# A change to a kernel

A Trainium2 kernel in raw Bass. Each change is traced through the code before it is run; then its result is given, and at the end why.

## The inputs

From the reference program:

~~~python
D_MODEL = 1024
BATCH = 1
SEQ = 512
DEPTH = 2
D_MIX = D_MODEL
GROUP = D_MIX // 4
HEAD_DIM = 64
N_HEADS = GROUP // HEAD_DIM
D_IN = 10 * GROUP
CONV_WIDTH = 31
RET_CHUNK = 128
RET_ROT_THETA = 10000.0
MOBA_BLOCK = 256
MOBA_TOPK = 3
MOBA_QCHUNK = 64
ROPE_THETA = 500000.0
ROT_DIM = HEAD_DIM // 4
POOL_WINDOWS = (2, 4, 8, 16)
POOL_GROUP = GROUP // len(POOL_WINDOWS)
D_FF = -(-8 * D_MODEL // (3 * 256)) * 256
NEG = -1e30
kernel_name = "hybrid_parallel_conv_ret_moba_pool"
_drawn_inputs = setup_inputs
def setup_inputs(seed: int = 0) -> dict:
    key = jax.random.key(seed)
    ks = jax.random.split(key, 24)
    f32 = jnp.float32
    nrm = lambda k, shp, sc: jax.random.normal(k, shp, f32) * sc
    L = DEPTH
    return {
        "x": nrm(ks[0], (BATCH, SEQ, D_MODEL), 1.0),
        "attn_pre_g": 1.0 + nrm(ks[1], (L, D_MODEL), 0.05),
        "w_in": nrm(ks[2], (L, D_MODEL, D_IN), D_MODEL ** -0.5),
        "conv_w": nrm(ks[3], (L, CONV_WIDTH, GROUP), CONV_WIDTH ** -0.5),
        "conv_b": nrm(ks[4], (L, GROUP), 0.02),
        "conv_ln_g": 1.0 + nrm(ks[5], (L, GROUP), 0.05),
        "conv_ln_b": nrm(ks[6], (L, GROUP), 0.02),
        "ret_gn_g": 1.0 + nrm(ks[7], (L, GROUP), 0.05),
        "ret_gn_b": nrm(ks[8], (L, GROUP), 0.02),
        "pool_w": nrm(ks[9], (L, len(POOL_WINDOWS), POOL_GROUP, POOL_GROUP), POOL_GROUP ** -0.5),
        "pool_b": nrm(ks[10], (L, GROUP), 0.02),
        "pool_scale": 1.0 + nrm(ks[11], (L, GROUP), 0.1),
        "w_out": nrm(ks[12], (L, D_MIX, D_MODEL), D_MIX ** -0.5),
        "attn_post_g": 1.0 + nrm(ks[13], (L, D_MODEL), 0.05),
        "ffn_pre_g": 1.0 + nrm(ks[14], (L, D_MODEL), 0.05),
        "w_gate": nrm(ks[15], (L, D_MODEL, D_FF), D_MODEL ** -0.5),
        "w_up": nrm(ks[16], (L, D_MODEL, D_FF), D_MODEL ** -0.5),
        "w_down": nrm(ks[17], (L, D_FF, D_MODEL), D_FF ** -0.5),
        "ffn_post_g": 1.0 + nrm(ks[18], (L, D_MODEL), 0.05),
    }
def setup_inputs(seed=0):
    import zlib
    import numpy as np
    out = dict(_drawn_inputs(seed))
    spreads = {}
    factors = {'conv_ln_b': 4.734, 'ret_gn_b': 5.349, 'pool_b': 2.938}
    for name, (base, spread) in spreads.items():
        noise = np.random.default_rng([zlib.crc32(name.encode()), seed]).standard_normal(out[name].shape)
        drawn = base * np.exp(spread * noise) if base else spread * noise
        out[name] = __import__('jax').numpy.asarray(drawn.astype(out[name].dtype))
    for name, factor in factors.items():
        out[name] = (out[name] * factor).astype(out[name].dtype)
    return out
~~~

## The kernel

This version passes the check below. Parts that the changes do not touch are left out, as marked.

~~~python
import math
from contextlib import ExitStack
import concourse.bass as bass
from concourse import mybir
F32 = mybir.dt.float32
F16 = mybir.dt.float16
BF16 = mybir.dt.bfloat16
I32 = mybir.dt.int32
ALU = mybir.AluOpType
ACT = mybir.ActivationFunctionType
AX_X = mybir.AxisListType.X
P = 128
DM = 1024
S = 512
L = 2
KT = DM // P
HALF = S // 2
NT = S // P
G = DM // 4
HD = 64
NH = G // HD
CW = 31
FF = 2816
FT = FF // P
WINDOWS = (2, 4, 8, 16)
SLOT = 2048
PARTS = 4
RAW = SLOT // PARTS
NRAW = 4
RING = 8
W_SCALE = 1024.0
A_SCALE = 32.0
UNSCALE = 1.0 / (W_SCALE * A_SCALE)
RSQRT_MAGIC = float(0x5F3759DF)
RS = -8192.0
RN = -1024.0 / 27.0
CONV_A, CONV_G, MQ, MK, MV, RQ, RK, RV, POOL, RG = range(10)
# ... lines 38 to 40 left out
N_IN, N_OUT, N_GU, N_DN = 10, 4, FT, FT // 2
# ... lines 42 to 44 left out
SLOTS = DN0 + N_DN
GU_HEAD = 4
DN_TAIL = 4
HALVES = ((0, 1), (2, 3))
TILES = (0, 1, 2, 3)
# ... lines 50 to 64 left out
PAIR = (0, 2, 6, 4)
# ... lines 66 to 68 left out
for slot, tiles in UNITS:
# ... lines 70 to 89 left out
AT = [dict(AT0) for _ in range(L)]
PAR = {}
PAR_COLS = 0
for name, cols in (("cw", 2 * CW), ("cb", 2),
                   ("lng", 2), ("lnb", 2), ("gng", 2), ("gnb", 2), ("pb", 2), ("ps", 2)):
# ... lines 95 to 100 left out
for name, _, cols, _ in PARX_FROM:
    PARX[name] = PARX_COLS
    PARX_COLS += cols
CST = {}
CST_COLS = 0
for name, cols in (("ident", P), ("tri", P), ("ident16", P // 2),
                   ("neg16", P // 2), ("rqc", NT * NH * 32), ("rqs", NT * NH * 32),
                   ("rkc", NT * NH * 32), ("rks", NT * NH * 32), ("mc", NT * NH * 8), ("ms", NT * NH * 8),
                   ("adj", 2 * 16)):
    CST[name] = CST_COLS
    CST_COLS += cols
def trunk_program(nc, x, weights, params, gains, pool_w, consts, out):
    with ExitStack() as ctx:
        def sb(name, shape, dt=F32):
            return ctx.enter_context(nc.sbuf_tensor(name, shape, dt))
        def sem(name):
            return ctx.enter_context(nc.semaphore(name))
        xs = sb("xs", [P, NT, DM])
# ... lines 119 to 121 left out
        gbc = sb("gbc", [P, 2, DM])
        sink = sb("sink", [P, DM], BF16)
        gt = sb("gt", [P, 2, HALF])[:, :, :]
        raw = sb("raw", [P, NRAW, RAW])
        ring = sb("ring", [P, RING, 2, SLOT], F16)
        U = sb("U", [P, FT * S])
# ... lines 128 to 133 left out
        ps = ctx.enter_context(nc.psum_tensor("ps", [P, 8 * 512], F32))
        bank = [ps[:, 512 * i:512 * (i + 1)] for i in range(8)]
        def C(name):
            at = CST[name]
# ... lines 138 to 141 left out
        fT = U[:, :].bitcast(F16).rearrange("p (h f t) -> p h f t", h=2, f=FT)
        def carve(buf, sizes):
            at, got = 0, []
# ... lines 145 to 150 left out
        ycat = ycat_w.bitcast(F16).rearrange("p (h k t) -> p h k t", h=2, k=KT)
        ubuf = ubuf_w.rearrange("p (c t) -> p c t", c=2)
# ... lines 153 to 178 left out
        state = state_w.rearrange("p (c e) -> p c e", c=2)
# ... lines 180 to 183 left out
        (rsx, rst, rsy, nmr, nms, sums, rinv, bst, mvr, cst_st, cmv, ssq, nv, ny, nh) = carve(
            small, [10, 10, 10, 10, 8, 8, 8, 48, 16, 12, 4, 8, 8, 8, 4])
# ... lines 186 to 189 left out
        def tok(t):
            return slice(P * t, P * (t + 1))
# ... lines 192 to 202 left out
        gain_in = [sem(f"gain_in{b}") for b in range(2)]
        consts_in = sem("consts_in")
        params_in = sem("params_in")
        maps_in = sem("maps_in")
        x_in = [sem(f"x_in{t}") for t in range(NT)]
        hi_split = sem("hi_split")
        lo_split = sem("lo_split")
        unit_done = sem("unit_done")
        mqT_sb = sem("mqT_sb")
        dve_tick = sem("dve_tick")
        setup_done = sem("setup_done")
        y_sq = sem("y_sq")
        x_upd = sem("x_upd")
# ... lines 216 to 269 left out
        mY_ps = sem("mY_ps")
        moba_hi = sem("moba_hi")
        moba_y = sem("moba_y")
        sil_done = sem("sil_done")
# ... lines 274 to 279 stand in the diff
            return l * NU + UNIT_AT[(slot, 2 * s + 1)] + 1
        def tile_no(l, slot, t):
            return l * NU + UNIT_AT[(slot, t)] + 1
        def slot_free(n):
            return l_of(n) * NU + LAST_OF[n % SLOTS] + 1
        def l_of(n):
            return n // SLOTS
        def hs(l, s):
            return 2 * l + s + 1
        def ts(l, t):
            return NT * l + t + 1
        def ths(l, t, h):
            return NH * (NT * l + t) + h + 1
# ... lines 293 to 302 left out
        def yno(kind, l, t):
            return NT * (2 * l + (kind == "fpost")) + t
# ... lines 305 to 310 left out
        def _(sp):
            def gain_load(g, l):
                sp.dma_start(gbc[:, g % 2, :], gains[l, g, :, :]).then_inc(gain_in[g % 2], 16)
            for t in range(2):
                sp.dma_start(xs[:, t, :], x[tok(t), :]).then_inc(x_in[t], 16)
            gain_load(1, 0)
            sp.dma_start(ident, consts[:, 0:P]).then_inc(ident_in, 16)
            for n in range(PARTS * L * SLOTS):
                l, at = n // (PARTS * SLOTS), n % (PARTS * SLOTS)
                if n == PARTS:
                    sp.dma_start(par[:, :, :], params).then_inc(params_in, 16)
                if n >= NRAW:
                    sp.wait_ge(lo_split, n - NRAW + 1)
                sp.dma_start(raw[:, n % NRAW, :], weights[n, :, :]).then_inc(
                    raw_in[n % NRAW], 16)
                if n == 2 * PARTS - 1:
                    for t in range(2, NT):
                        sp.dma_start(xs[:, t, :], x[tok(t), :]).then_inc(x_in[t], 16)
                if n == 3 * PARTS - 1:
                    sp.dma_start(cst[:, P:], consts[:, P:]).then_inc(consts_in, 16)
                    sp.wait_ge(dve_tick, 1)
                    for i in range(L):
                        for g in range(4):
                            r = slice(HD * (g % 2), HD * (g % 2) + HD)
                            sp.dma_start(bd[r, i, g // 2, r], pool_w[i, g, :, :]).then_inc(maps_in, 16)
                if at == PARTS * (GU0 + 3) - 1:
                    sp.wait_ge(mPT_ps, ths(l, NT - 1, NH - 1))
                    gain_load(0, l)
                    sp.wait_ge(mPV, ths(l, NT - 1, NH - 1))
                    gain_load(3, l)
                if at == PARTS * (GU0 + 20) - 1:
                    sp.wait_ge(x_upd, yno("post", l, NT - 1) + 1)
                    gain_load(2, l)
# ... lines 344 to 353 stand in the diff
            pool.wait_ge(params_in, 16)
            for l in range(L):
                for name, source, cols, scale in PARX_FROM:
                    nc.gpsimd.tensor_scalar(parx[:, l, PARX[name]:PARX[name] + cols],
                                            par[:, l, PAR[source]:PAR[source] + cols], scale, 1.0, ALU.mult,
                                            ALU.mult).then_inc(setup_done, 1)
            for l in range(L):
                cw = par[:, l, PAR["cw"]:PAR["cw"] + 2 * CW]
                nc.gpsimd.tensor_scalar(cw, cw, 0.5 * UNSCALE, 1.0, ALU.mult, ALU.mult).then_inc(setup_done, 1)
            pool.wait_ge(setup_done, SCALED)
            for l in range(L):
                pbs = parx[:, l, PARX["pbs"]:PARX["pbs"] + 2]
                nc.gpsimd.tensor_tensor(pbs, pbs, par[:, l, PAR["ps"]:PAR["ps"] + 2],
                                        ALU.mult).then_inc(setup_done, 1)
        @block.tensor
        def _(pe):
            mm = nc.tensor.matmul
            freed_by = [None] * 8
            def take(b, sem, value):
                if freed_by[b] is not None:
                    pe.wait_ge(*freed_by[b])
                freed_by[b] = (sem, value)
            def split3(dst, w, a, first, last, weights_still, **kw):
                for i, (pw, pa) in enumerate(((0, 0), (0, 1), (1, 0))):
                    st, mv_ = (w[pw], a[pa]) if weights_still else (a[pa], w[pw])
                    ins = mm(dst, st, mv_, start=first and i == 0, stop=last and i == 2, **kw)
                return ins
            def transpose(dst, src):
                return nc.tensor.transpose(dst, src, ident)
            def last_read(l, slot, s):
                if slot >= GU0:
                    return f_sb, fno(l, slot - GU0, 2 * s)
                return {CONV_A: (hb_sb, hs(l, s)), CONV_G: (glu_th, hs(l, s)), RQ: (rot_done, 2 * hs(l, s) - 1),
                        RK: (rot_done, 2 * hs(l, s)), RV: (rv_sb, hs(l, s)), POOL: (pool_u, hs(l, s)),
                        MQ: (mq_sb, hs(l, s)), MK: (mk_sb, hs(l, s)), MV: (mv_sb, hs(l, s)),
                        RG: (ret_g, hs(l, s))}[slot]
# ... lines 390 to 395 stand in the diff
                w = [ring[:, (l * SLOTS + slot) % RING, p, :].rearrange(
                    "p (k n) -> p k n", k=KT if wide else 2) for p in range(2)]
                pre = {0: "pre", GU0: "fpre"}.get(slot)
                if pre:
                    pe.wait_ge(h_lo, xno(pre, l, tiles[-1]) + 1)
                if slot < OUT0:
                    b = unit_bank(slot, s)
# ... lines 403 to 409 stand in the diff
                                cols, rows = slice(P * c, P * (c + 1)), half(s)
                            last = split3(b256(b)[:, c, :], [w[0][:, k, cols], w[1][:, k, cols]],
                                          [hT[:, 0, k, rows], hT[:, 1, k, rows]],
                                          k == 0, k == KT - 1, slot not in TOKEN_MAJOR)
                elif wide:
                    f = slot - GU0
                    dst = gu_tiles(f, tiles)
                    for b in ([unit_bank(slot, s)] if len(tiles) == 2 else [2 * (f % 2), 2 * (f % 2) + 1]):
# ... lines 418 to 424 stand in the diff
                                          k == 0, k == KT - 1, True)
                else:
                    kind, n = ("post", slot - OUT0) if slot < GU0 else ("fpost", slot - DN0)
                    if kind == "post" and t % 2 == 0:
                        pe.wait_ge((moba_y, conv_y, ret_y, pool_y)[n], hs(l, s))
# ... lines 430 to 446 stand in the diff
                pe.wait_ge(xn_sb, n + 1)
                for b in (PAIR[t], PAIR[t] + 1):
                    take(b, h_lo, n + 1)
                for k in range(KT):
                    last = transpose(b128(PAIR[t] + k // 4)[:, k % 4, :], xn[t % 2][:, P * k:P * (k + 1)])
                last.then_inc(hT_ps, 1)
            def rows_of(h):
                return slice(HD * (h % 2), HD * (h % 2) + HD)
            def ret_T(l, t):
                pe.wait_ge(rot_done, 2 * hs(l, t // 2))
                take(4, retT_sb, ts(l, t))
                for q in range(2):
                    for c in range(2):
                        last = transpose(b128(4)[:, 2 * q + c, :], qk[:, q, t % 2, P * c:P * (c + 1)])
                last.then_inc(retT_ps, 1)
            def ret_S(l, t):
# ... lines 463 to 465 left out
                for h in range(NH):
                    r = rows_of(h)
                    last = mm(b128((6, 4)[h % 2])[:, h // 2, :], rT[r, 2 + h // 2, :], rT[r, h // 2, :],
                              start=True, stop=True)
                last.then_inc(retS_ps, 1)
            def ret_O(l, t):
                pe.wait_ge(retS_sb, 2 * ts(l, t))
                pe.wait_ge(rv_sb, hs(l, t // 2))
                if t:
                    pe.wait_ge(state_sb, (NT - 1) * l + t)
                take(5, retO_sb, ts(l, t))
                o = bank[5][:, 0:NH * HD].rearrange("p (h e) -> p h e", h=NH)
                for c in range(2):
                    for h in (2 * c, 2 * c + 1):
                        last = mm(o[:, h, :], sm[:, h, :], rv[:, t, HD * h:HD * (h + 1)], start=h == 0,
                                  stop=t == 0 and h == NH - 1, skip_group_check=True)
                    if t:
                        last = mm(bank[5][:, P * c:P * (c + 1)], rT[:, c, :], state[:, c, :], start=False,
                                  stop=c == 1, skip_group_check=True)
                if t < NT - 1:
                    take(6, state_sb, (NT - 1) * l + t + 1)
                    for c in range(2):
                        pc = slice(P * c, P * (c + 1))
                        last = mm(b128(6)[:, c, :], qk[:, 1, t % 2, pc], rv[:, t, pc], start=True, stop=True)
                last.then_inc(retO_ps, 1)
            def to_channels(b, src, done):
                for c in range(2):
                    for t in range(2):
                        last = transpose(b256(b)[:, c, tok(t)], src[:, t, P * c:P * (c + 1)])
                last.then_inc(done, 1)
# ... lines 496 to 499 left out
            def conv_T(l, s):
                pe.wait_ge(conv_sb, hs(l, s))
                take(5, convN_sb, 2 * hs(l, s))
                for t in range(2):
                    for c in range(2):
                        last = transpose(b256(5)[:, t, P * c:P * (c + 1)], cacc[:, c, tok(t)])
                last.then_inc(convT_ps, 1)
# ... lines 507 to 510 left out
            def pool_Y(l, s):
                pe.wait_ge(pool_sb, hs(l, s))
                pe.wait_ge(maps_in, 16 * 4 * L)
                take(6, pool_y32, 2 * hs(l, s))
                for c in range(2):
                    last = mm(b256(6)[:, c, :], bd[:, l, c, :], pooled[:, c, :], start=True, stop=True)
                last.then_inc(poolY_ps, 1)
            def moba_T(l, t):
                pe.wait_ge(mrot, hs(l, t // 2))
                take(4, mkT_sb, ts(l, t))
                for q in range(2):
                    for c in range(2):
                        last = transpose(b128(4)[:, 2 * q + c, :], mqk[:, q, t % 2, P * c:P * (c + 1)])
                last.then_inc(mT_ps, 1)
            def moba_S(l, t, h0):
                if h0 == 0:
                    pe.wait_ge(consts_in, 16)
# ... lines 528 to 537 left out
            def moba_PT(l, t, h):
                pe.wait_ge(mP, ths(l, t, h))
                take(5, mPT_sb, ths(l, t, h))
                for j in range(t + 1):
                    last = transpose(b128(5)[:, j, :], pr[:, h % 2, tok(j)])
                last.then_inc(mPT_ps, 1)
            def moba_O(l, t, h):
# ... lines 545 to 548 left out
                for j in range(t + 1):
                    last = mm(bank[7][:, HD * h:HD * (h + 1)], pT[:, h % 2, j, :],
                              mv[:, j, HD * h:HD * (h + 1)], start=j == 0, stop=j == t)
                last.then_inc(mPV, 1)
# ... lines 553 to 556 left out
            def moba_stage(l, s, k):
# ... lines 558 to 563 left out
                if k >= 2:
                    moba_O(l, *th_of(k - 2, 0))
                    moba_O(l, *th_of(k - 2, 1))
                if 1 <= k <= 4:
# ... lines 568 to 574 stand in the diff
                        if at == AT[l]["ret_T", t]: ret_T(l, t)
                        if at == AT[l]["ret_S", t]: ret_S(l, t)
                        if at == AT[l]["ret_O", t]: ret_O(l, t)
                    if at == AT[l]["ret_Y", s]: ret_Y(l, s)
                    if at == AT[l]["conv_T", s]: conv_T(l, s)
                    if at == AT[l]["conv_Y", s]: conv_Y(l, s)
                    if at == AT[l]["pool_Y", s]: pool_Y(l, s)
                    for i in range(2):
                        if at == AT[l]["moba_T", 2 * s + i]: moba_T(l, 2 * s + i)
                    for k in range(6):
                        if at == AT[l]["moba_stage", 6 * s + k]: moba_stage(l, s, k)
                    if at == AT[l]["moba_Y", s]: moba_Y(l, s)
                for t in TILES:
                    if at == AT[l]["fpre_T", t]: h_T("fpre", l, t)
                if l + 1 < L:
# ... lines 590 to 596 stand in the diff
                    unit(l, i, lambda part: small_products(l, TICK0[i] + part))
        @block.scalar
        def _(act):
            A = nc.scalar.activation
# ... lines 601 to 606 stand in the diff
                    act.wait_ge(y_sq, n)
# ... lines 608 to 613 stand in the diff
                    act.wait_ge(x_upd, yno(*(("post", l) if kind == "fpre" else ("fpost", l - 1)), t) + 1)
# ... lines 615 to 620 stand in the diff
            def hi_of(src, ready, kt, l, s, scale, done):
                act.wait_ge(ready, hs(l, s) * (2 if ready is pool_y32 else 1))
                copy(ycat[:, 0, kt:kt + 2, half(s)], src, scale).then_inc(done, 1)
            th_read, ybuf_read = [], []
# ... lines 625 to 632 left out
            def glu_tanh(l, s):
                act.wait_ge(unit_done, unit_no(l, CONV_G, s))
                th_free((hb_sb, hs(l, s)))
                A(th, b256(unit_bank(CONV_G, s)), ACT.Tanh, scale=0.5 * UNSCALE).then_inc(glu_th, 1)
            def rg_tanh(l, s):
                act.wait_ge(unit_done, unit_no(l, RG, s))
                th_free((ret_g, hs(l, s)))
                A(th, b256(unit_bank(RG, s)), ACT.Tanh, scale=0.5 * UNSCALE).then_inc(rg_th, 1)
# ... lines 641 to 675 left out
            def from_unit(l, slot, s, dst, done):
                act.wait_ge(unit_done, unit_no(l, slot, s))
                copy(dst, b256(unit_bank(slot, s)), UNSCALE).then_inc(done, 1)
# ... lines 679 to 683 left out
            def ret_O_copy(l, t):
# ... lines 685 to 687 left out
                copy(osb[:, t % 2, :], bank[5][:, 0:G]).then_inc(retO_sb, 1)
            def moba_in(l, s, q):
                slot, done = ((MQ, mq_sb), (MK, mk_sb))[q]
                act.wait_ge(unit_done, unit_no(l, slot, s))
                if l or s:
                    act.wait_ge(mT_ps, ts(l, 2 * s) - 1)
                copy(mqk[:, q, :, :], b256(unit_bank(slot, s)),
                     UNSCALE * (HD ** -0.5 if q == 0 else 1.0)).then_inc(done, 1)
            def m_T_copy(l, t):
# ... lines 697 to 699 left out
                if l:
                    act.wait_ge(mS_ps, ths(l - 1, NT - 1, NH - 1))
                copy(mqT[:, t % 2, :, :], b128(4)[:, 0:2, :]).then_inc(mqT_sb, 1)
                copy(mkT[:, :, tok(t)], b128(4)[:, 2:4, :]).then_inc(mkT_sb, 1)
            def m_exp(l, t, h):
# ... lines 705 to 712 left out
                A(pr[:, h % 2, 0:w], bank[(4, 6)[h % 2]][:, 0:w], ACT.Exp, bias=nms[:, c:c + 1],
                  accum_out=sums[:, c:c + 1]).then_inc(mP, 1)
# ... lines 715 to 730 left out
            def silu(l, f, tiles):
                n = fno(l, f, tiles[0])
                act.wait_ge(unit_done, tile_no(l, GU0 + f, tiles[0]))
                if n > 2:
                    act.wait_ge(f_sb, n - 2)
                A(sil[:, n % 2, 0:P * len(tiles)], gu_tiles(f, tiles)[0], ACT.Silu,
                  scale=UNSCALE).then_inc(sil_done, 1)
            def hidden_hi(l, f, tiles):
                n = fno(l, f, tiles[0])
                act.wait_ge(f_sb, n)
                copy(fT[:, 0, f, span(tiles)], fbuf[:, n % 2, 0:P * len(tiles)]).then_inc(f_hi, 1)
            def hidden_steps(l, i0, i1):
                for i in range(i0, i1):
# ... lines 744 to 747 left out
                    if 3 in tiles:
                        split_hi(l * SLOTS + GU0 + f + RING)
            def split_hi(*slots):
                for n in slots:
                    if n >= L * SLOTS:
                        continue
                    if n >= RING:
                        act.wait_ge(unit_done, slot_free(n - RING))
                    for part in range(PARTS):
                        i = PARTS * n + part
                        act.wait_ge(raw_in[i % NRAW], 16 * (i // NRAW + 1))
                        copy(ring[:, n % RING, 0, raw_part(part)], raw[:, i % NRAW, :], W_SCALE).then_inc(hi_split, 1)
            square_x("pre", 0, 0)
            square_x("pre", 0, 1)
# ... lines 762 to 787 stand in the diff
                moba_in(l, 0, 1)
                split_hi(z + 7)
                m_T_copy(l, 0)
                m_T_copy(l, 1)
                glu_tanh(l, 1)
                m_stage(l, 0, 0)
                split_hi(z + 8)
                m_stage(l, 0, 1)
                split_hi(z + 9)
                moba_in(l, 1, 0)
                split_hi(z + 10)
                moba_in(l, 1, 1)
                split_hi(z + 11)
# ... lines 801 to 849 left out
                split_hi(z + 17)
                square_y("post", l, 0)
                square_x("fpre", l, 0)
                square_y("post", l, 1)
                h_hi_of("fpre", l, 0)
                square_x("fpre", l, 1)
                square_y("post", l, 2)
                h_hi_of("fpre", l, 1)
                square_x("fpre", l, 2)
                split_hi(z + 18)
                square_y("post", l, 3)
                split_hi(z + 19)
                h_hi_of("fpre", l, 2)
                square_x("fpre", l, 3)
                hidden_steps(l, 0, 1)
                split_hi(z + 20)
                h_hi_of("fpre", l, 3)
                split_hi(z + 21)
# ... lines 868 to 883 stand in the diff
            ticks = [0]
            def tick(ins):
                ins.then_inc(dve_tick, 1)
                ticks[0] += 1
                return ticks[0]
            def after(n=None):
                dve.wait_ge(dve_tick, ticks[0] if n is None else n)
            def rsqrt(cols, fill=None):
                xx, tt, yy = rsx[:, cols], rst[:, cols], rsy[:, cols]
                after()
                tick(V.tensor_scalar(yy.bitcast(I32), xx.bitcast(I32), -0.5, RSQRT_MAGIC, ALU.mult, ALU.add))
                for step, c in enumerate((-3.0, -12.0, -768.0)):
# ... lines 896 to 898 left out
                    after(n)
                    if cols.stop - cols.start == 2:
                        for i in (cols.start, cols.start + 1):
                            n = tick(V.tensor_scalar(rst[:, i:i + 1], rsy[:, i:i + 1], rsy[:, i:i + 1],
                                                     rsx[:, i:i + 1], ALU.mult, ALU.mult))
                    else:
# ... lines 905 to 907 left out
                        after(n)
                        n = tick(V.tensor_tensor(tt, tt, xx, ALU.mult))
                    if fill:
                        fill()
                    after(n)
                    ins = V.scalar_tensor_tensor(out=yy, in0=tt, scalar=c, in1=yy, op0=ALU.add, op1=ALU.mult)
                    if step < 2:
                        tick(ins)
                return ins
            def split_lo(*slots):
                for slot in slots:
                    if slot >= L * SLOTS:
                        continue
                    for part in range(PARTS):
                        n = PARTS * slot + part
                        dve.wait_ge(hi_split, n + 1)
# ... lines 924 to 933 stand in the diff
                tick(V.tensor_scalar(h, y, y, v, ALU.mult, ALU.mult))
                after()
                tick(V.scalar_tensor_tensor(out=h, in0=h, scalar=-10.0 / 3.0, in1=h, op0=ALU.add, op1=ALU.mult))
                after()
                tick(V.scalar_tensor_tensor(out=y, in0=h, scalar=5.0, in1=y, op0=ALU.add, op1=ALU.mult))
                after()
                tick(V.tensor_scalar(h, y, y, v, ALU.mult, ALU.mult))
                after()
                tick(V.scalar_tensor_tensor(out=y, in0=h, scalar=-64.0 / 3.0, in1=y, op0=ALU.add, op1=ALU.mult))
# ... lines 943 to 948 stand in the diff
                    dve.wait_ge(gain_in[0], 16 * (2 * l + (1 if kind == "post" else 2)))
                tick(V.scalar_tensor_tensor(out=pair(t), in0=pair(t), scalar=r, in1=gbc[:, 0, :], op0=ALU.mult,
                                            op1=ALU.mult))
# ... lines 952 to 958 stand in the diff
                    dve.wait_ge(gain_in[1], 16 * (2 * l + (1 if kind == "pre" else 2)))
                if n > 1:
                    dve.wait_ge(hT_ps, n - 1)
                if kind == "fpre" and t == 1:
                    dve.wait_ge(convT_ps, hs(l, 1))
                    dve.wait_ge(mY_ps, hs(l, 1))
# ... lines 965 to 970 stand in the diff
                                       op1=ALU.subtract).then_inc(h_lo, 1)
            def lo_of(src, ready, kt, l, s, scale, done):
                dve.wait_ge(ready, hs(l, s))
                V.scalar_tensor_tensor(out=ycat[:, 1, kt:kt + 2, half(s)], in0=src, scalar=scale,
                                       in1=ycat[:, 0, kt:kt + 2, half(s)], op0=ALU.mult,
                                       op1=ALU.subtract).then_inc(done, 1)
            def glu(l, s):
                dve.wait_ge(unit_done, unit_no(l, CONV_A, s))
                dve.wait_ge(glu_th, hs(l, s))
                at = CW - 1 + HALF * s
                V.scalar_tensor_tensor(out=hbuf[:, :, at:at + HALF], in0=th, scalar=1.0,
                                       in1=b256(unit_bank(CONV_A, s)), op0=ALU.add,
                                       op1=ALU.mult).then_inc(hb_sb, 1)
            tap_tick = [0, 0]
            taps_done = {}
            def conv(l, s, n):
                if (l, s) not in taps_done:
# ... lines 988 to 991 left out
                    if s == 0:
                        dve.wait_ge(hT_ps, xno("pre", l, NT - 1) + 1)
                for i in range(taps_done[(l, s)], min(taps_done[(l, s)] + n, 2 * CW)):
                    k, c = i // 2, i % 2
                    src = hbuf[:, c, HALF * s + k:HALF * s + k + HALF]
# ... lines 997 to 999 left out
                    else:
                        after(tap_tick[c])
                        ins = V.scalar_tensor_tensor(out=cacc[:, c, :], in0=src, scalar=w,
# ... lines 1003 to 1035 left out
            def rotate(out_, u, cos, sin, n, w):
# ... lines 1037 to 1043 left out
                tick(V.tensor_tensor(mb[:, :, 1, :], u[:, :, 0, :], sin, ALU.mult))
                after()
                return V.tensor_tensor(out_, ma, mb, ALU.add)
# ... lines 1047 to 1049 left out
            def ret_rotate(l, s, q):
                slot = (RQ, RK)[q]
                dve.wait_ge(unit_done, unit_no(l, slot, s))
                if l or s:
                    dve.wait_ge(retO_ps, ts(l, 2 * s) - 1)
                u = bank[unit_bank(slot, s)][:, :].rearrange("p (a h d) -> p a h d", h=2, d=32)
                dst = qk[:, q, :, :].rearrange("p t (a h d) -> p (t a) h d", h=2, d=32)
                rotate(dst, u, table(("rqc", "rkc")[q], s, 32), table(("rqs", "rks")[q], s, 32), 2 * NH,
                       32).then_inc(rot_done, 1)
                scratch_read[:] = [(rot_done, 2 * hs(l, s) - 1 + q)]
            def moba_rotate(l, s):
                dve.wait_ge(mq_sb, hs(l, s))
# ... lines 1062 to 1067 stand in the diff
                    ins = rotate(u, u, table("mc", s, 8), table("ms", s, 8), 2 * NH, 8)
                    if q == 0:
                        scratch_read[:] = [(dve_tick, tick(ins))]
                    else:
# ... lines 1072 to 1081 left out
            def ret_state(l, t):
                dve.wait_ge(retO_ps, ts(l, t))
                if t == 0:
                    after(zeroed[0])
                else:
                    dve.wait_ge(state_sb, (NT - 1) * l + t)
                for i in range(2):
                    r = slice(HD * i, HD * i + HD)
                    ins = V.tensor_tensor(state[r, :, r], state[r, :, r], b128(6)[r, 0:2, r], ALU.add)
# ... lines 1091 to 1123 left out
            def pool_windows(l, s):
# ... lines 1125 to 1129 left out
                at = 16 + HALF * s
# ... lines 1131 to 1147 left out
                for i, (r, c, v) in enumerate(sums_):
                    ins = V.scalar_tensor_tensor(out=pooled[r, c, :], in0=v, scalar=1.0 / WINDOWS[i],
# ... lines 1150 to 1174 left out
            def hidden(l, f, tiles):
# ... lines 1176 to 1179 left out
                V.scalar_tensor_tensor(out=fbuf[:, n % 2, 0:w], in0=gu_tiles(f, tiles)[1],
                                       scalar=UNSCALE * A_SCALE, in1=sil[:, n % 2, 0:w], op0=ALU.mult,
                                       op1=ALU.mult).then_inc(f_sb, 1)
            def hidden_lo(l, f, tiles):
                n, w = fno(l, f, tiles[0]), P * len(tiles)
                dve.wait_ge(f_hi, n)
                V.tensor_tensor(fT[:, 1, f, span(tiles)], fbuf[:, n % 2, 0:w], fT[:, 0, f, span(tiles)],
                                ALU.subtract).then_inc(f_lo, 1)
            def hidden_steps(l, i0, i1):
                for i in range(i0, i1):
                    f, tiles = HIDDEN[i]
                    hidden(l, f, tiles)
                    if i:
                        hidden_lo(l, *HIDDEN[i - 1])
# ... lines 1194 to 1199 stand in the diff
            norm_x("pre", 0, 1)
# ... lines 1201 to 1232 stand in the diff
                moba_rotate(l, 0)
                split_lo(z + 7)
                conv(l, 0, 8)
                m_max(l, 0, 0)
                m_max(l, 0, 1)
                split_lo(z + 8)
                glu(l, 1)
# ... lines 1240 to 1242 left out
                split_lo(z + 9)
                conv(l, 0, 10)
                split_lo(z + 10)
                conv(l, 0, 8)
                moba_rotate(l, 1)
                split_lo(z + 11)
# ... lines 1249 to 1309 left out
                split_lo(z + 17)
                norm_y("post", l, 0)
                norm_x("fpre", l, 0)
                norm_y("post", l, 1)
                h_lo_of("fpre", l, 0)
                norm_x("fpre", l, 1)
                norm_y("post", l, 2)
                h_lo_of("fpre", l, 1)
                norm_x("fpre", l, 2)
                split_lo(z + 18)
                norm_y("post", l, 3)
                split_lo(z + 19)
                h_lo_of("fpre", l, 2)
                norm_x("fpre", l, 3)
                hidden_steps(l, 0, 1)
                split_lo(z + 20)
                h_lo_of("fpre", l, 3)
                split_lo(z + 21)
# ... lines 1328 to 1344 stand in the diff
    return np.cos(ang), np.sin(ang)
def constants():
    import numpy as np
# ... lines 1348 to 1384 left out
    for slot, blk in BLOCK_OF.items():
# ... lines 1386 to 1412 left out
~~~

## The check

Each version is built for the chip and then run in the instruction-level simulator with its race detector on. The run must end, and the outputs must be finite and agree with the reference within bounds. A version can fail by a data race, a semaphore race, a deadlock, NaN or inf, wrong values, a read of memory that it has not written, or a refusal by the build. The simulator fills memory that was never written with NaN and refuses most reads of bytes that still belong to an earlier tile.

## Change 1, to the kernel above

~~~diff
--- before.py
+++ after.py
@@ -274,6 +274,8 @@
         f_sb = sem("f_sb")
         f_hi = sem("f_hi")
         f_lo = sem("f_lo")
+        dn_half = sem("dn_half")
+        out_ready = sem("out_ready")
         stored = sem("stored")
         raw_in = [sem(f"raw_in{i}") for i in range(NRAW)]
         def unit_no(l, slot, s):
@@ -344,10 +346,11 @@
                     if l + 1 < L:
                         sp.wait_ge(xn_sb, xno("fpre", l, NT - 1) + 1)
                         gain_load(1, l + 1)
-            for t in range(NT):
-                sp.wait_ge(x_upd, yno("fpost", L - 1, t) + 1)
-                sp.dma_start(out[tok(t), :], xs[:, t, :]).then_inc(stored, 16)
-            sp.wait_ge(stored, 16 * NT)
+            for i in range(2 * NT):
+                t, cols = i // 2, slice(512 * (i % 2), 512 * (i % 2 + 1))
+                sp.wait_ge(out_ready, i + 1)
+                sp.dma_start(out[tok(t), cols], xs[:, t, cols]).then_inc(stored, 16)
+            sp.wait_ge(stored, 32 * NT)
         SCALED = L * (len(PARX_FROM) + 1)
         @block.gpsimd
         def _(pool):
@@ -390,6 +393,7 @@
             def unit(l, i, between):
                 slot, tiles = UNITS[i]
                 s, t = tiles[0] // 2, tiles[0]
+                between(0)
                 if FIRST_OF[slot] == i:
                     pe.wait_ge(lo_split, PARTS * (l * SLOTS + slot + 1))
                 wide = slot < OUT0 or GU0 <= slot < DN0
@@ -403,7 +407,8 @@
                     take(b, *last_read(l, slot, s))
                     for c in range(2):
                         for k in range(KT):
-                            between(KT * c + k)
+                            if c or k:
+                                between(KT * c + k)
                             if slot in TOKEN_MAJOR:
                                 cols, rows = slice(0, G), tok(2 * s + c)
                             else:
@@ -418,7 +423,8 @@
                         take(b, *last_read(l, slot, s))
                     for c in range(2):
                         for k in range(KT):
-                            between(KT * c + k)
+                            if c or k:
+                                between(KT * c + k)
                             cols = slice(P * c, P * (c + 1))
                             last = split3(dst[c], [w[0][:, k, cols], w[1][:, k, cols]],
                                           [hT[:, 0, k, span(tiles)], hT[:, 1, k, span(tiles)]],
@@ -430,17 +436,20 @@
                     if n == 0:
                         for b in (PAIR[t], PAIR[t] + 1):
                             take(b, x_upd, yno(kind, l, t) + 1)
-                    for c in range(2):
+                    src = ycat if kind == "post" else fT
+                    final = (l, slot, t) == (L - 1, SLOTS - 1, NT - 1)
+                    for i, (m, c) in enumerate([(i // 2, i % 2) if final else (i % 2, i // 2) for i in range(4)]):
                         k = (4, 0, 2, 6)[n] + c if kind == "post" else 2 * n + c
-                        src = ycat if kind == "post" else fT
+                        if i:
+                            between(i)
                         if kind == "fpost" and t in (0, 2):
                             pe.wait_ge(f_lo, fno(l, k, t))
-                        for m in range(2):
-                            between(2 * c + m)
-                            cols = slice(512 * m, 512 * (m + 1))
-                            last = split3(bank[PAIR[t] + m][:, :], [w[0][:, c, cols], w[1][:, c, cols]],
-                                          [src[:, 0, k, tok(t)], src[:, 1, k, tok(t)]], n == 0 and c == 0,
-                                          c == 1 and n == (N_OUT if kind == "post" else N_DN) - 1, False)
+                        cols = slice(512 * m, 512 * (m + 1))
+                        last = split3(bank[PAIR[t] + m][:, :], [w[0][:, c, cols], w[1][:, c, cols]],
+                                      [src[:, 0, k, tok(t)], src[:, 1, k, tok(t)]], n == 0 and c == 0,
+                                      c == 1 and n == (N_OUT if kind == "post" else N_DN) - 1, False)
+                        if final and i == 1:
+                            last.then_inc(dn_half, 1)
                 last.then_inc(unit_done, 1)
             def h_T(kind, l, t):
                 n = xno(kind, l, t)
@@ -568,7 +577,7 @@
                     moba_PT(l, *th_of(k - 1, 1))
             def small_products(l, at):
                 for t in (2, 3):
-                    if l and at == AT[l]["pre_T", t]: h_T("pre", l, t)
+                    if at == AT[l]["pre_T", t]: h_T("pre", l, t)
                 for s in range(2):
                     for i in range(2):
                         t = 2 * s + i
@@ -590,7 +599,7 @@
                     for t in (0, 1):
                         if at == AT[l]["pre_T", t]: h_T("pre", l + 1, t)
             pe.wait_ge(ident_in, 16)
-            for t in TILES:
+            for t in (0, 1):
                 h_T("pre", 0, t)
             for l in range(L):
                 for i in range(NU):
@@ -601,6 +610,8 @@
             def copy(dst, src, scale=1.0):
                 return A(dst, src, ACT.Copy, scale=scale)
             def square_y(kind, l, t):
+                if l < 0:
+                    return
                 n = yno(kind, l, t)
                 act.wait_ge(unit_done, tile_no(l, OUT0 + N_OUT - 1 if kind == "post" else SLOTS - 1, t))
                 if n:
@@ -608,6 +619,8 @@
                 A(sink[:, :], pair(t), ACT.Square, scale=UNSCALE * DM ** -0.5,
                   accum_out=ssq[:, t:t + 1]).then_inc(y_sq, 1)
             def square_x(kind, l, t):
+                if l == L:
+                    return
                 if kind == "pre" and l == 0:
                     act.wait_ge(x_in[t], 16)
                 else:
@@ -615,6 +628,8 @@
                 A(pair(t), xs[:, t, :], ACT.Square, scale=DM ** -0.5,
                   accum_out=ssq[:, 4 + t:5 + t]).then_inc(x_sq, 1)
             def h_hi_of(kind, l, t):
+                if l == L:
+                    return
                 act.wait_ge(hT_ps, xno(kind, l, t) + 1)
                 copy(hT[:, 0, :, tok(t)], pair(t).rearrange("p (k t) -> p k t", k=KT),
                      A_SCALE / RN).then_inc(h_hi, 1)
@@ -762,26 +777,18 @@
             split_hi(0)
             h_hi_of("pre", 0, 0)
             h_hi_of("pre", 0, 1)
-            split_hi(1)
-            square_x("pre", 0, 2)
-            square_x("pre", 0, 3)
+            split_hi(1, 2)
             act.wait_ge(setup_done, SCALED + L)
-            split_hi(2)
-            h_hi_of("pre", 0, 2)
-            h_hi_of("pre", 0, 3)
             split_hi(3)
             for l in range(L):
                 z = l * SLOTS
-                if l:
-                    square_y("fpost", l - 1, 3)
-                    h_hi_of("pre", l, 2)
-                    square_x("pre", l, 3)
-                    glu_tanh(l, 0)
-                    split_hi(z + 4)
-                    h_hi_of("pre", l, 3)
-                else:
-                    glu_tanh(l, 0)
-                    split_hi(4)
+                square_x("pre", l, 2)
+                square_y("fpost", l - 1, 3)
+                h_hi_of("pre", l, 2)
+                square_x("pre", l, 3)
+                glu_tanh(l, 0)
+                split_hi(z + 4)
+                h_hi_of("pre", l, 3)
                 split_hi(z + 5)
                 moba_in(l, 0, 0)
                 split_hi(z + 6)
@@ -868,16 +875,19 @@
                 hidden_steps(l, 1, len(HIDDEN))
                 hidden_hi(l, *HIDDEN[-1])
                 split_hi(*(z + DN0 + c + RING for c in range(N_DN - DN_TAIL)))
-                last_layer = l == L - 1
-                for t in range(3):
-                    square_y("fpost", l, t)
-                    if not last_layer:
-                        if t:
-                            h_hi_of("pre", l + 1, t - 1)
-                        square_x("pre", l + 1, t)
-                if not last_layer:
-                    split_hi(*(z + SLOTS + c for c in range(RING - DN_TAIL, 4)))
-            square_y("fpost", L - 1, 3)
+                square_y("fpost", l, 0)
+                square_x("pre", l + 1, 0)
+                square_y("fpost", l, 1)
+                h_hi_of("pre", l + 1, 0)
+                square_x("pre", l + 1, 1)
+                square_y("fpost", l, 2)
+                h_hi_of("pre", l + 1, 1)
+            for m in range(2):
+                act.wait_ge(*((dn_half, 1) if m == 0 else (unit_done, tile_no(L - 1, SLOTS - 1, NT - 1))))
+                if m == 0:
+                    act.wait_ge(y_sq, yno("fpost", L - 1, NT - 1))
+                A(sink[:, 512 * m:512 * (m + 1)], bank[PAIR[NT - 1] + m][:, :], ACT.Square, scale=UNSCALE * DM ** -0.5,
+                  accum_out=ssq[:, NT - 1 + 4 * m:NT + 4 * m]).then_inc(y_sq, 1)
         @block.vector
         def _(dve):
             V = nc.vector
@@ -924,10 +934,13 @@
                         V.scalar_tensor_tensor(out=ring[:, slot % RING, 1, raw_part(part)], in0=raw[:, n % NRAW, :],
                                                scalar=W_SCALE, in1=ring[:, slot % RING, 0, raw_part(part)],
                                                op0=ALU.mult, op1=ALU.subtract).then_inc(lo_split, 1)
-            def rstd(c, mean_done):
+            def rstd(c, mean_done, other=None):
                 v, y, h = nv[:, c:c + 1], ny[:, c:c + 1], nh[:, c % 4:c % 4 + 1]
                 dve.wait_ge(*mean_done)
-                tick(V.tensor_scalar(v, ssq[:, c:c + 1], 1e-6, None, ALU.add))
+                if other is None:
+                    tick(V.tensor_scalar(v, ssq[:, c:c + 1], 1e-6, None, ALU.add))
+                else:
+                    tick(V.tensor_scalar(v, ssq[:, c:c + 1], ssq[:, other:other + 1], 1e-6, ALU.add, ALU.add))
                 after()
                 tick(V.tensor_scalar(y.bitcast(I32), v.bitcast(I32), -0.5, RSQRT_MAGIC, ALU.mult, ALU.add))
                 after()
@@ -943,6 +956,11 @@
                 after()
                 return y
             def norm_y(kind, l, t):
+                if l < 0:
+                    return
+                if (kind, l) == ("fpost", L - 1):
+                    norm_out(t)
+                    return
                 n = yno(kind, l, t)
                 r = rstd(t, (y_sq, n + 1))
                 if t == 0:
@@ -952,7 +970,23 @@
                 after()
                 V.scalar_tensor_tensor(out=xs[:, t, :], in0=pair(t), scalar=UNSCALE / RN, in1=xs[:, t, :],
                                        op0=ALU.mult, op1=ALU.add).then_inc(x_upd, 1)
+            def norm_out(t):
+                n = yno("fpost", L - 1, t)
+                final = t == NT - 1
+                r = rstd(t, (y_sq, n + 1 + final), 4 + t if final else None)
+                if t == 0:
+                    dve.wait_ge(gain_in[0], 16 * 2 * L)
+                for m in range(2):
+                    cols = slice(512 * m, 512 * (m + 1))
+                    src = bank[PAIR[t] + m][:, :]
+                    at = tick(V.scalar_tensor_tensor(out=src, in0=src, scalar=r, in1=gbc[:, 0, cols], op0=ALU.mult,
+                                                     op1=ALU.mult))
+                    after(at)
+                    V.scalar_tensor_tensor(out=xs[:, t, cols], in0=src, scalar=UNSCALE / RN, in1=xs[:, t, cols],
+                                           op0=ALU.mult, op1=ALU.add).then_inc(out_ready, 1)
             def norm_x(kind, l, t):
+                if l == L:
+                    return
                 n = xno(kind, l, t)
                 r = rstd(4 + t, (x_sq, n + 1))
                 if t == 0:
@@ -965,6 +999,8 @@
                 V.scalar_tensor_tensor(out=xn[t % 2], in0=xs[:, t, :], scalar=r, in1=gbc[:, 1, :], op0=ALU.mult,
                                        op1=ALU.mult).then_inc(xn_sb, 1)
             def h_lo_of(kind, l, t):
+                if l == L:
+                    return
                 dve.wait_ge(h_hi, xno(kind, l, t) + 1)
                 V.scalar_tensor_tensor(out=hT[:, 1, :, tok(t)], in0=pair(t).rearrange("p (k t) -> p k t", k=KT),
                                        scalar=A_SCALE / RN, in1=hT[:, 0, :, tok(t)], op0=ALU.mult,
@@ -1062,6 +1098,7 @@
                 dve.wait_ge(mk_sb, hs(l, s))
                 if s == 0:
                     dve.wait_ge(hT_ps, xno("pre", l, NT - 2) + 1)
+                    dve.wait_ge(consts_in, 16)
                 for q in range(2):
                     u = mqk[:, q, :, :].rearrange("p t (a d) -> p (t a) d", d=HD)[:, :, 0:16].rearrange(
                         "p a (h d) -> p a h d", h=2)
@@ -1194,6 +1231,10 @@
                     if 3 in tiles:
                         split_lo(l * SLOTS + GU0 + f + RING)
             zeroed = [0]
+            def zero(l):
+                dve.wait_ge(unit_done, unit_no(l, CONV_A, 0))
+                tick(V.memset(state, 0.0))
+                zeroed[0] = tick(V.memset(ubuf[:, :, 0:16], 0.0))
             tick(V.memset(bd[:, :, :, :], 0.0))
             tick(V.memset(hbuf[:, :, 0:CW - 1], 0.0))
             norm_x("pre", 0, 0)
@@ -1201,32 +1242,20 @@
             split_lo(0)
             h_lo_of("pre", 0, 0)
             h_lo_of("pre", 0, 1)
-            split_lo(1)
-            norm_x("pre", 0, 2)
-            norm_x("pre", 0, 3)
-            split_lo(2)
-            h_lo_of("pre", 0, 2)
-            h_lo_of("pre", 0, 3)
+            split_lo(1, 2)
+            dve.wait_ge(setup_done, SCALED + L)
             split_lo(3)
-            dve.wait_ge(setup_done, SCALED + L)
             for l in range(L):
                 z = l * SLOTS
-                if l:
-                    norm_x("pre", l, 2)
-                    norm_y("fpost", l - 1, 3)
-                    h_lo_of("pre", l, 2)
-                    norm_x("pre", l, 3)
-                    glu(l, 0)
-                    split_lo(z + 4)
-                    h_lo_of("pre", l, 3)
-                else:
-                    glu(l, 0)
-                    split_lo(4)
-                    dve.wait_ge(consts_in, 16)
+                norm_x("pre", l, 2)
+                norm_y("fpost", l - 1, 3)
+                h_lo_of("pre", l, 2)
+                norm_x("pre", l, 3)
+                glu(l, 0)
+                split_lo(z + 4)
+                h_lo_of("pre", l, 3)
                 split_lo(z + 5)
-                dve.wait_ge(unit_done, unit_no(l, CONV_A, 0))
-                tick(V.memset(state, 0.0))
-                zeroed[0] = tick(V.memset(ubuf[:, :, 0:16], 0.0))
+                zero(l)
                 conv(l, 0, 6)
                 split_lo(z + 6)
                 conv(l, 0, 6)
@@ -1328,17 +1357,14 @@
                 hidden_steps(l, 1, len(HIDDEN))
                 hidden_lo(l, *HIDDEN[-1])
                 split_lo(*(z + DN0 + c + RING for c in range(N_DN - DN_TAIL)))
-                last_layer = l == L - 1
-                for t in range(3):
-                    norm_y("fpost", l, t)
-                    if not last_layer:
-                        if t:
-                            h_lo_of("pre", l + 1, t - 1)
-                        if t < 2:
-                            norm_x("pre", l + 1, t)
-                if not last_layer:
-                    split_lo(*(z + SLOTS + c for c in range(RING - DN_TAIL, 4)))
-            norm_y("fpost", L - 1, 3)
+                norm_y("fpost", l, 0)
+                norm_x("pre", l + 1, 0)
+                norm_y("fpost", l, 1)
+                h_lo_of("pre", l + 1, 0)
+                norm_x("pre", l + 1, 1)
+                norm_y("fpost", l, 2)
+                h_lo_of("pre", l + 1, 1)
+            norm_out(NT - 1)
 def rotary_table(dim, theta, np):
     inv = 1.0 / (theta ** (np.arange(0, dim, 2, dtype=np.float32) / np.float32(dim)))
     ang = (np.arange(S, dtype=np.float32)[:, None] * inv[None, :].astype(np.float32)).astype(np.float32)
~~~

### Trace

1. Hunks in order.
 - New semaphores `dn_half`, `out_ready`.
 - SP stores eight 512-column pieces of `xs`, gated by `out_ready`; `stored` target becomes 128.
 - `unit` calls `between(0)` before its own waits and takes. Wide loops skip part 0.
 - The two-row-group loop becomes one loop over (m, c), with a different order for the final unit, which also increments `dn_half`.
 - `small_products` runs `h_T("pre", 0, 2)` and `(…, 3)` in layer 0; the prologue keeps tiles 0 and 1.
 - ACT: guards for l < 0 and l == L; prologue reordered; tail squares banks 4 and 5 separately into `ssq` columns 3 and 7.
 - DVE: `rstd` gains `other`; `norm_out`; guards; the `consts_in` wait moves into `moba_rotate`; `zero(l)`; the prologue and layer tail mirror ACT.

2. Output path. `norm_out(t)` increments `out_ready` once per m, so t=0 gives 1, 2; t=1 gives 3, 4; t=3 gives 7, 8. SP's i=0 waits 1 and reads `xs[:, 0, 0:512]`; i=5 waits 6 and reads t=2, columns 512:1024; i=7 waits 8. All increments come from DVE, a strict FIFO engine, and the instruction that increments is the one that writes that piece. `stored` receives 8·16 = 128 = `32 * NT`. Closed.

3. Does anything still wait for `x_upd` of the last fpost, now never incremented? SP's old wait is removed. SP's other wait names "post". `square_x` waits for ("fpost", l-1), so only layer 0. The take at n == 0 registers `(x_upd, 13..16)` for the banks, but it is waited on only by a later take of that bank. In the last layer the "pre" transposes of l+1 sit under `if l + 1 < L`, and units with n > 0 do not take. No waiter remains.

4. Moving `between(0)`. Before, the product at part 0 came after the unit's waits and before its first matmul. It needed nothing from that unit's matmuls, so moving it forward removes waits ahead of it and cannot create a cycle. Could it meet another `freed_by`? Only if product and unit used the same bank. Then the old order would have made the product wait for a reader of a unit not yet issued, a stall in PE's own stream; so the banks differ. Could a product have leaned on a removed wait for its data? The printed ones carry their own: `h_T` waits `xn_sb`, `ret_T` waits `rot_done`, `ret_O` waits `retS_sb`, `rv_sb`, `state_sb`, `pool_Y` waits `pool_sb` and `maps_in`, `conv_T` waits `conv_sb`, `moba_T` waits `mrot`, `moba_PT` waits `mP`. The waits of `ret_S`, `moba_S` and `moba_O` are partly left out, so nothing is claimed there.

5. Tick coverage. Old two-row-group ticks were 2c+m = 0, 1, 2, 3. New ones are 0 from the top, then i = 1, 2, 3. Wide units give 0, then 1..15. Does the loop's `i` shadow the argument of `unit`? It does, but the argument's last use, `FIRST_OF[slot] == i`, is earlier, and the lambda reads the outer loop's `i`. No tick is lost or repeated.

6. Matmul order. For normal units (i % 2, i // 2) gives (m,c) = (0,0), (1,0), (0,1), (1,1), the old order. The `f_lo` wait runs before both m of each c. For the final unit the order is (0,0), (0,1), (1,0), (1,1). Here n = 10, so start is false everywhere, and stop falls on c == 1 in each bank. Banks 4 and 5 each sum the same products. `dn_half` is attached to the last matmul of bank 4, and the Trainium skill's TensorE page says matmuls complete in program order, so ACT's read of bank 4 is ordered while PE writes bank 5, a different bank. `f_lo` is skipped for t = 3 as before; t = 2 waited for it.

7. Tail squares. `yno("fpost", 1, 3)` = 4·3+3 = 15. ACT waits `y_sq` 15, given by the t=2 square, then adds two, reaching 17; DVE waits n + 1 + 1 = 17. `ssq` has 8 columns and 7:8 is in range. Column 7 was last read by `rstd(7)` of `norm_x("fpre", 1, 3)`; `h_hi_of("fpre", 1, 3)` waited for `hT_ps` behind that `xn_sb`, so the overwrite is ordered. The halves of `sink` are disjoint, and the older write is covered by the wait for 15. Each half carries scale DM**-0.5, so the two sums add to the full mean. `tensor_scalar` with one [P,1] pointer and an immediate is an ordinary pair of scalar operands. Closed.

8. `norm_out` data. Bank PAIR[t]+m is multiplied in place, `after(at)` waits, then `xs` is written. Its reads of `xs` follow `norm_y("post", …)` through `x_upd`, ACT's square and `x_sq`. The gain wait 16·2·2 = 64 equals the old 16·(2+2). `gbc[:, 0, cols]` matches the columns. The values are unchanged.

9. Layer 0 start. PE: h_T 0, h_T 1, then unit 0 waits `lo_split` 4 and `h_lo` 2. DVE reaches `h_lo` 2 after `split_lo(0)`; ACT likewise. Then slots 1, 2, the `setup_done` wait and slot 3. Pool needs only `params_in`, issued at n = 4. SP loads x tiles 2 and 3 at n = 7 and constants at n = 11, where `dve_tick` 1 comes from the first memset. At n = 12 it needs `lo_split` 9, supplied from slot 2. No cycle.

10. Then ACT: square 2, hi 2, square 3, `glu_tanh`, slot 4, hi 3; DVE: norm 2, lo 2, norm 3, `glu`, slot 4, lo 3. This is layer 1's existing order, and `AT` holds equal copies per layer, so PE's ticks for pre_T 2 and 3 are at layer 1's places. Slots 0..3 are ready, as in layer 1. `conv` waits `hT_ps` 4 and `moba_rotate` waits 3, protecting storage still used by `xn`.

11. Could `square_x("pre", 0, 2)` write banks 6 and 7, or tile 3 banks 4 and 5, under a PE access, since layer 0 waits only for `x_in`? In layer 1 the square starts once `x_upd` is there, the same value on which a unit's take of those banks would proceed. A unit using them before pre_T 2 or 3 would therefore collide in the old layer 1 too. PE's first layer-0 use is the transpose, behind `xn_sb`, behind `x_sq`. Later users take against `h_lo`. Closed.

12. Constants. The DVE wait now precedes the first printed table use, in `moba_rotate(0, 0)`; between its old and new place stand `split_lo`, `zero`, `conv` and `glu`, which read no `cst`. `ident` has its own semaphore. `zero` keeps the CONV_A wait.

13. Layer tail. The removed `split_*` over range(RING - DN_TAIL, 4) = range(4, 4) is empty. The preceding split reaches z+SLOTS-11+6+8 = z+SLOTS+3, so slot 4 of the next layer is next. The sequence y0, x0, y1, h0, x1, y2, h1, x2, y3 is unchanged on ACT. DVE also keeps its order.

14. Weighing. No fault was found. The riskiest access is ACT's read of bank 4 during the final unit, closed by `last.then_inc(dn_half, 1)` with `act.wait_ge(...(dn_half, 1))`; next comes the layer-0 square into banks 6 and 7, closed by `xn_sb` before `h_T`. The residual risk is a partly unseen small product that leaned on a unit's waits. The forecast is a pass.

Verdict before the run: it passes the check (chance of passing: 87 in 100).

### Result

The version passed the check.

## Why change 1 passed

A near version failed with a data race:

~~~text
RaceCondition: Single-core race (core 0)
READ(raw) without proper synchronization with prior op WRITE(raw) that updates raw_in0 to 832, but this READ only waited on raw_in0 >= 816. The prior op is SDMA packets on HWDGE queue of SP (qSPDynamicHW) engines 0,1,2,3,4,5,6,7,8,9,10,11,12,13,14,15 (#224 on engine 0).
Prior Instruction I-482 :  SP DMACopy wait:S[lo_split]>=201 out=[dt.float32@raw_set:[[2048, 128], [1, 512]]] in=[dt.float32@weights_dram_set+13369344:[[512, 128], [1, 512]]] queue=qSPDynamicHW mode=Copy oob_is_err=True cce_op=AluOpType.bypass single_packet=False ant_dge_precooked=True  update:S[raw_in0]+=16
[cut]
~~~

From that version to this one:

~~~diff
--- before.py
+++ after.py
@@ -394,4 +394,5 @@
                 slot, tiles = UNITS[i]
                 s, t = tiles[0] // 2, tiles[0]
+                between(0)
                 if FIRST_OF[slot] == i:
                     pe.wait_ge(lo_split, PARTS * (l * SLOTS + slot + 1))
@@ -407,5 +408,6 @@
                     for c in range(2):
                         for k in range(KT):
-                            between(KT * c + k)
+                            if c or k:
+                                between(KT * c + k)
                             if slot in TOKEN_MAJOR:
                                 cols, rows = slice(0, G), tok(2 * s + c)
@@ -422,5 +424,6 @@
                     for c in range(2):
                         for k in range(KT):
-                            between(KT * c + k)
+                            if c or k:
+                                between(KT * c + k)
                             cols = slice(P * c, P * (c + 1))
                             last = split3(dst[c], [w[0][:, k, cols], w[1][:, k, cols]],
@@ -438,5 +441,6 @@
                     for i, (m, c) in enumerate([(i // 2, i % 2) if final else (i % 2, i // 2) for i in range(4)]):
                         k = (4, 0, 2, 6)[n] + c if kind == "post" else 2 * n + c
-                        between(i)
+                        if i:
+                            between(i)
                         if kind == "fpost" and t in (0, 2):
                             pe.wait_ge(f_lo, fno(l, k, t))
@@ -879,8 +883,4 @@
                 square_y("fpost", l, 2)
                 h_hi_of("pre", l + 1, 1)
-                split_hi(z + SLOTS)
-                split_hi(z + SLOTS + 1)
-                split_hi(z + SLOTS + 2)
-                split_hi(z + SLOTS + 3)
             for m in range(2):
                 act.wait_ge(*((dn_half, 1) if m == 0 else (unit_done, tile_no(L - 1, SLOTS - 1, NT - 1))))
@@ -1365,8 +1365,4 @@
                 norm_y("fpost", l, 2)
                 h_lo_of("pre", l + 1, 1)
-                split_lo(z + SLOTS)
-                split_lo(z + SLOTS + 1)
-                split_lo(z + SLOTS + 2)
-                split_lo(z + SLOTS + 3)
             norm_out(NT - 1)
 def rotary_table(dim, theta, np):
~~~

The easiest place to break was the layer tail, where weight slots are split ahead for the next layer.

By the code, `SLOTS` = 10 + 4 + 22 + 11 = 47 and `DN0` = 36. The line `split_hi(*(z + DN0 + c + RING for c in range(N_DN - DN_TAIL)))` runs c = 0 to 6, so in layer 0 it covers slots 44 to 50. The removed call covered `range(RING - DN_TAIL, 4)`, which is empty. The next slot is 51, taken by `split_hi(z + 4)`. Each raw piece is thus converted once per engine.

The near version added `split_hi(z + SLOTS)` to `+ 3`, and the same `split_lo` calls, so slots 47 to 50 were split twice. SP reuses a raw buffer as soon as `lo_split` reaches `n - NRAW + 1`. The DMA in the message waits for 201, so n = 204, part 0 of slot 51; its offset 13369344 = 204·65536 agrees. The first split of slot 50 part 0 already supplies 201. A second read of `raw` buffer 0, covered only by `raw_in0 >= 816` (slot 50), then meets the DMA that raises it to 832. The reader's line is cut; it is likely an ACT duplicate.

The rule, from the code: one split per piece, because the first `lo_split` increment gives the buffer away.

On a chip. No chip run of this version is shown, and a pass in the simulator leaves that open.

The trace in hindsight. Step 13 decided the place that the near version breaks: the removed range is empty and the earlier split reaches z+SLOTS+3. Its recount holds. It did not say what a second split would do.

Step 12 is false where it lists "`split_lo`, `zero`, `conv` and `glu`" between the two places of the `consts_in` wait. `glu(l, 0)` stands before `split_lo(z + 4)`, and `glu(l, 1)` after `moba_rotate(l, 0)`; `h_lo_of("pre", l, 3)` is the missing entry. The conclusion stands.

Step 11 argued from layer 1, with the unit banks left out; step 12's claim about `conv` also rests on unprinted lines, and step 4 left the partly printed products open. The pass settles those doubts for the simulator only. Step 14 ranked the bank 4 read highest, not the tail splits.

To carry over. When calls that consume a recycled staging buffer are moved or merged across a layer boundary, list the slot numbers each call covers and check that every slot is consumed exactly once per engine, since the first consumption already releases the buffer to the next DMA.
